# A change to a kernel

A Trainium2 kernel in raw Bass. Each change is traced through the code before it is run; then its result is given, and at the end why.

## The inputs

From the reference program:

~~~python
D_MODEL = 1024
BATCH = 1
SEQ = 512
DEPTH = 2
N_MIXERS = 2
ROPE_THETA = 500000.0
RMS_EPS = 1e-6
Q_BLOCK = 128
MLA_HEADS = 16
MLA_NOPE = 128
MLA_ROPE = 64
MLA_V = 128
MLA_QK = MLA_NOPE + MLA_ROPE
MLA_Q_LORA = 384
MLA_KV_LORA = 256
MLA_IN = MLA_Q_LORA + MLA_KV_LORA + MLA_ROPE + MLA_HEADS * MLA_V
NSA_HEADS = 16
NSA_GROUPS = 4
NSA_HPG = NSA_HEADS // NSA_GROUPS
NSA_DK = 96
NSA_DV = 64
NSA_ROT = NSA_DK // 4
CMP_LEN = 32
CMP_STRIDE = 16
SEL_LEN = 64
N_SELECT = 16
WINDOW = 512
NSA_Q_BLOCK = 64
SEL_FORCE = 1e4
NSA_SIZES = (NSA_HEADS * NSA_DK,
             NSA_GROUPS * NSA_DK, NSA_GROUPS * NSA_DV,
             NSA_GROUPS * NSA_DK, NSA_GROUPS * NSA_DV,
             NSA_GROUPS * NSA_DK, NSA_GROUPS * NSA_DV,
             3 * NSA_HEADS, NSA_HEADS * NSA_DV)
NSA_IN = sum(NSA_SIZES)
kernel_name = "hybrid_mla_nsa_gated_trunk"
_drawn_inputs = setup_inputs
def setup_inputs(seed: int = 0) -> dict:
    key = jax.random.key(seed)
    k = jax.random.split(key, 24)
    n_mla = (DEPTH + N_MIXERS - 1) // N_MIXERS
    n_nsa = (DEPTH + N_MIXERS - 2) // N_MIXERS
    def dense(kk, shape):
        return jax.random.normal(kk, shape, jnp.float32) * shape[-2] ** -0.5
    def gain(kk, shape):
        return 1.0 + 0.05 * jax.random.normal(kk, shape, jnp.float32)
    x = jax.random.normal(k[0], (BATCH, SEQ, D_MODEL), jnp.float32)
    offsets = jax.random.randint(k[1], (BATCH, 1), 0, 1024, dtype=jnp.int32)
    positions = offsets + jnp.arange(SEQ, dtype=jnp.int32)[None, :]
    return {
        "x": x,
        "positions": positions,
        "norm_g": gain(k[2], (DEPTH, D_MODEL)),
        "mla_w_in": dense(k[3], (n_mla, D_MODEL, MLA_IN)),
        "mla_g_cq": gain(k[4], (n_mla, MLA_Q_LORA)),
        "mla_w_uq": dense(k[5], (n_mla, MLA_Q_LORA, MLA_HEADS * MLA_QK)),
        "mla_g_ckv": gain(k[6], (n_mla, MLA_KV_LORA)),
        "mla_w_ukv": dense(k[7], (n_mla, MLA_KV_LORA, MLA_HEADS * (MLA_NOPE + MLA_V))),
        "mla_g_q": gain(k[8], (n_mla, MLA_QK)),
        "mla_g_k": gain(k[9], (n_mla, MLA_QK)),
        "mla_w_out": dense(k[10], (n_mla, MLA_HEADS * MLA_V, D_MODEL)),
        "nsa_w_in": dense(k[11], (n_nsa, D_MODEL, NSA_IN)),
        "nsa_g_q": gain(k[12], (n_nsa, NSA_DK)),
        "nsa_g_k": gain(k[13], (n_nsa, 3, NSA_DK)),
        "nsa_pe_k": 0.02 * jax.random.normal(k[14], (n_nsa, CMP_LEN, NSA_DK), jnp.float32),
        "nsa_w1_k": dense(k[15], (n_nsa, CMP_LEN * NSA_DK, NSA_DK)),
        "nsa_w2_k": dense(k[16], (n_nsa, NSA_DK, NSA_DK)),
        "nsa_pe_v": 0.02 * jax.random.normal(k[17], (n_nsa, CMP_LEN, NSA_DV), jnp.float32),
        "nsa_w1_v": dense(k[18], (n_nsa, CMP_LEN * NSA_DV, NSA_DV)),
        "nsa_w2_v": dense(k[19], (n_nsa, NSA_DV, NSA_DV)),
        "nsa_w_out": dense(k[20], (n_nsa, NSA_HEADS * NSA_DV, D_MODEL)),
    }
def setup_inputs(seed=0):
    import zlib
    import numpy as np
    out = dict(_drawn_inputs(seed))
    spreads = {}
    factors = {'norm_g': 3.798,
     'mla_g_cq': 8.0,
     'mla_g_ckv': 7.961,
     'mla_g_q': 8.0,
     'mla_g_k': 8.0,
     'nsa_g_q': 8.0,
     'nsa_g_k': 8.0,
     'nsa_pe_k': 8.0,
     'nsa_pe_v': 64.0}
    for name, (base, spread) in spreads.items():
        noise = np.random.default_rng([zlib.crc32(name.encode()), seed]).standard_normal(out[name].shape)
        drawn = base * np.exp(spread * noise) if base else spread * noise
        out[name] = __import__('jax').numpy.asarray(drawn.astype(out[name].dtype))
    for name, factor in factors.items():
        out[name] = (out[name] * factor).astype(out[name].dtype)
    return out
~~~

## The kernel

This version passes the check below. Parts that the changes do not touch are left out, as marked.

~~~python
from contextlib import ExitStack
import numpy as np
import concourse.bass as bass
from concourse import mybir
F32 = mybir.dt.float32
F32R = mybir.dt.float32r
BF16 = mybir.dt.bfloat16
I32 = mybir.dt.int32
ACT = mybir.ActivationFunctionType
ALU = mybir.AluOpType
AX = mybir.AxisListType
P = 128
SEQ, DM = 512, 1024
NT = SEQ // P
# ... lines 15 to 18 left out
H = 16
NOPE, ROPE, DV0 = 128, 64, 128
QK = NOPE + ROPE
HQK = QK // 2
CQ, CKV = 384, 256
KQ, KKV = CQ // P, CKV // P
CC = CQ + CKV + ROPE
ZZ = H * DV0
HALF0 = ROPE // 2
WQ, WKV = QK, NOPE + DV0
G, HPG, DK, DV = 4, 4, 96, 64
# ... lines 30 to 34 left out
QW = H * DK
KVW = 3 * G * (DK + DV)
KC, VC, KS, VS, KW, VW = 0, 384, 640, 1024, 1280, 1664
GW = 3 * H
Z1 = H * DV
FREQS = HALF0 + HALF1
KP = 4
CW = 512
# ... lines 43 to 47 left out
class Order:
    def __init__(self, eng, sem):
        self.eng, self.sem, self.n, self.base = eng, sem, 0, 0
    def link(self, ins):
        ins.then_inc(self.sem, 1)
        self.n += 1
        self.eng.wait_ge(self.sem, self.base + self.n)
# ... lines 55 to 64 left out
def trunk(nc, x, positions, inv_freq, norm_g, mla_w_in, mla_g_cq, mla_w_uq, mla_g_ckv, mla_w_ukv,
          mla_g_q, mla_g_k, mla_w_out, nsa_w_in, nsa_g_q, nsa_g_k, nsa_pe_k, nsa_w1_k, nsa_w2_k,
          nsa_pe_v, nsa_w1_v, nsa_w2_v, nsa_w_out, out):
    with ExitStack() as whole:
        names = set()
        def sem(name):
            assert name not in names
            names.add(name)
            return whole.enter_context(nc.semaphore(name))
        def sb(ctx, name, shape, dt=F32):
            return ctx.enter_context(nc.sbuf_tensor(name, shape, dt))
        keep = lambda name, shape, dt=F32: sb(whole, name, shape, dt)
        whole.enter_context(nc.allow_non_contiguous_dma(reason="gains and positions are short"))
        bank = [whole.enter_context(nc.psum_tensor(f"bank{b}", [P, 512], F32)) for b in range(8)]
        x_sb = keep("x_sb", [P, NT, DM])
        ident = keep("ident", [P, P])
        identb = keep("identb", [P, P], BF16)
        causal = keep("causal", [P, P], BF16)
        cmask = keep("cmask", [P, NT, NC])
        zeros = keep("zeros", [P, NT * NC])
        minus_half = keep("minus_half", [P, 16])
        tcos = keep("tcos", [P, NT + 1, FREQS])
        tsin = keep("tsin", [P, NT + 1, FREQS])
        g_x = keep("g_x", [P, 2, DM // P])
        g_c = keep("g_c", [P, KQ + KKV])
        gq0 = keep("gq0", [P, QK])
        gk0 = keep("gk0", [P, QK])
# ... lines 92 to 105 stand in the diff
                plan.append((w, col0, width, chunks, what, kt // KP, piece_base[0], acc_base[0]))
# ... lines 107 to 155 stand in the diff
                        for j in range(ppc):
                            pe.wait_ge(w_lo_made, p0 + c * ppc + j + 1)
                            for t in range(NT):
                                a = a0 + c * NT + t
                                if j == 0 and (not isinstance(a, int) or a >= NT):
                                    pe.wait_ge(acc_free, a - NT + 1)
                                for k in range(KP):
                                    kt = j * KP + k
                                    tok = slice(t * P, (t + 1) * P)
                                    last = mm3(nc, bank[t][:, 0:width],
                                               (act_hi[:, kt, tok], act_lo[:, kt, tok]),
                                               (w_hi[j % 2][:, k, 0:width], w_lo[j % 2][:, k, 0:width]),
                                               start=kt == 0, stop=kt == ppc * KP - 1)
                                if j == ppc - 1:
                                    last.then_inc(acc_done, 1)
                            nc.tensor.matmul(bank[4][:, 0:P], identb[:, :], identb[:, :], start=True,
                                             stop=True).then_inc(w_used, 1)
                    first = 1 if a0 == 0 else 0
                    if first:
                        chunk(0)
                    if chunks > first:
                        with pe.Fori(first, chunks) as c:
                            chunk(c)
            def evacuation(eng):
                for w, col0, width, chunks, what, ppc, p0, a0 in plan:
                    with eng.Fori(0, chunks) as c:
                        for t in range(NT):
                            eng.wait_ge(acc_done, a0 + c * NT + t + 1)
                            evacuate(what, t, c * width, width, bank[t][:, 0:width]).then_inc(acc_free, 1)
            return load, split_hi, split_lo, products, evacuation
        with ExitStack() as ctx:
# ... lines 187 to 193 left out
            loaded, pos_clear = sem("loaded"), sem("pos_clear")
# ... lines 195 to 198 left out
            def _(sp):
                sp.wait_ge(pos_clear, 1)
                row = lambda ap: ap.rearrange("(a d) -> a d", a=1)
                pieces = [
# ... lines 203 to 206 left out
                    (g_x[:, :, :], norm_g.rearrange("l (k p) -> p l k", p=P)),
                    (g_c[:, 0:KQ], mla_g_cq[0].rearrange("(k p) -> p k", p=P)),
                    (g_c[:, KQ:KQ + KKV], mla_g_ckv[0].rearrange("(k p) -> p k", p=P)),
# ... lines 210 to 212 left out
                ] + [(gk1[:, b, :], row(nsa_g_k[0, b]).to_broadcast([P, DK])) for b in range(3)]
                for dst, src in pieces:
# ... lines 215 to 220 stand in the diff
                o = Order(pool, pool_order)
                nc.gpsimd.memset(pos_i[:, :], 0).then_inc(pos_clear, 1)
# ... lines 223 to 236 left out
            def _(dve):
                o = Order(dve, dve_order)
                dve.wait_ge(loaded, 16 * (12 + NT))
# ... lines 240 to 257 left out
            def _(act):
                act.wait_ge(table_ready, 1)
                nc.scalar.activation(tsin[:, :, :].rearrange("p t f -> p (t f)"), red[:, :], ACT.Sin)
# ... lines 261 to 267 stand in the diff
            ms = sb(ctx, f"ms_{tag}", [P, NT, 2])
            squared, factor, scaled = sem(f"squared_{tag}"), sem(f"factor_{tag}"), sem(f"scaled_{tag}")
# ... lines 270 to 273 left out
            def _(act):
                o = Order(act, act_o)
                for t in range(NT if norm else 0):
# ... lines 277 to 282 stand in the diff
                                         scale=gain[:, k:k + 1] if gain is not None else 1.0
                                         ).then_inc(hi_made, 1)
            @block.gpsimd
            def _(pool):
                o = Order(pool, pool_o)
                for t in range(NT if norm else 0):
                    n = len(norm)
                    pool.wait_ge(act_o, n * (t + 1))
# ... lines 291 to 298 stand in the diff
                    dve.wait_ge(factor, t + 1)
                    for s, (c0, width) in enumerate(norm):
                        last = nc.vector.tensor_scalar(normed[:, t, c0:c0 + width], src[:, t, c0:c0 + width],
                                                       ms[:, t, s:s + 1], None, ALU.mult)
                    last.then_inc(scaled, 1)
                for k in range(kt):
                    dve.wait_ge(hi_made, k + 1)
                    g = gain[:, k:k + 1] if gain is not None else 1.0
                    nc.vector.scalar_tensor_tensor(dst_lo[:, k, :], bank[k % 8][:, :], g,
                                                   dst_hi[:, k, :].bitcast(F32), ALU.mult,
                                                   ALU.subtract).then_inc(lo_made, 1)
            @block.tensor
            def _(pe):
                if norm:
                    pe.wait_ge(scaled, NT)
                for k in range(kt):
                    if k >= 8:
                        pe.wait_ge(lo_made, k - 7)
                    for t in range(NT):
# ... lines 318 to 332 stand in the diff
            @block.tensor
            def _(pe):
                products(pe)
            @block.vector
            def _(dve):
                evacuation(dve)
        with ExitStack() as layer:
            z_sb = sb(layer, "z_sb", [P, NT, ZZ])
            silu_done = sem("silu_done0")
            with ExitStack() as proj:
                c_hi = sb(layer, "c_hi", [P, KQ + KKV, SEQ], F32R)
                c_lo = sb(layer, "c_lo", [P, KQ + KKV, SEQ], F32R)
                kpe_sb = sb(layer, "kpe_sb", [P, NT, ROPE])
                kpe_ms = sb(layer, "kpe_ms", [P, NT, 2])
                c_sb = sb(proj, "c_sb", [P, NT, CC])
                with ExitStack() as ph:
# ... lines 349 to 361 stand in the diff
                    dve_o, kpe_sq = sem("dve_o_pe"), sem("kpe_sq")
                    block = ctx.enter_context(nc.Block())
                    @block.scalar
                    def _(act):
                        for t in range(NT):
                            nc.scalar.activation(junk[:, :], c_sb[:, t, CQ + CKV:CC], ACT.Square,
# ... lines 368 to 370 left out
                        for t in range(NT):
                            nc.scalar.activation(z_sb[:, t, :], z_sb[:, t, :], ACT.Silu).then_inc(silu_done, 1)
                    @block.vector
                    def _(dve):
                        o = Order(dve, dve_o)
                        o.link(nc.vector.memset(kpe_ms[:, :, 0:1], EPS))
                        pe_in = c_sb[:, :, CQ + CKV:CC]
# ... lines 378 to 387 left out
                        nc.vector.tensor_tensor(kpe_sb[:, :, 0:HALF0], rot[:, 0], rot[:, 1], ALU.subtract)
                        nc.vector.tensor_tensor(kpe_sb[:, :, HALF0:ROPE], rot[:, 2], rot[:, 3], ALU.add)
                        nc.vector.tensor_scalar(kpe_ms[:, :, 1:2], kpe_ms[:, :, 1:2], EPS, None, ALU.add)
                with ExitStack() as ctx:
# ... lines 392 to 400 stand in the diff
                sq_junk = sb(ctx, "sq_junk", [P, QK + NOPE])
                ms = sb(ctx, "ms_qk", [P, NT, 2])
# ... lines 403 to 419 left out
                wq_of = lambda w, k: w[:, k * WQ:(k + 1) * WQ]
                wkv_of = lambda w, k: w[:, KQ * WQ + k * WKV:KQ * WQ + (k + 1) * WKV]
                block = ctx.enter_context(nc.Block())
                def positive(v):
                    return not isinstance(v, int) or v > 0
                @block.sync
                def _(sp):
                    def load(n):
                        if positive(n):
                            sp.wait_ge(wh_ready, n)
                        sp.dma_start(wh_raw[:, 0:KQ * WQ].rearrange("p (k c) -> p k c", k=KQ),
                                     mla_w_uq[0].rearrange("(k p) c -> p k c", p=P)[:, :, bass.ds(n * WQ, WQ)]
                                     ).then_inc(wh_landed, 16)
                        sp.dma_start(wh_raw[:, KQ * WQ:].rearrange("p (k c) -> p k c", k=KKV),
                                     mla_w_ukv[0].rearrange("(k p) c -> p k c", p=P)[:, :, bass.ds(n * WKV, WKV)]
                                     ).then_inc(wh_landed, 16)
# ... lines 436 to 445 left out
                def _(pe):
# ... lines 447 to 460 left out
                    def turn(n, t):
# ... lines 462 to 465 left out
                        for part in range(4):
                            src = (qn, kn)[part // 2][:, t, (part % 2) * HQK:(part % 2 + 1) * HQK]
                            last = nc.tensor.transpose(x_bank[t % 2][0:HQK, part * P:(part + 1) * P], src, ident[:, :])
                        last.then_inc(x_done, 1)
                    def scores(h, a, i):
# ... lines 471 to 473 left out
                        dst = score_bank[i % 2]
# ... lines 475 to 517 left out
                def _(act):
                    def split_weights(n, a):
# ... lines 520 to 522 left out
                        nc.scalar.activation(wh_hi[a][:, :], wh_raw[:, :], ACT.Copy).then_inc(wh_hi_made, 1)
                    def stats(n, t):
# ... lines 525 to 527 left out
                        src = p_bank[t % 2]
# ... lines 529 to 532 left out
                        nc.scalar.activation(v_all[:, t, bass.ds(n * DV0, DV0)], src[:, QK + NOPE:QK + NOPE + DV0],
                                             ACT.Copy).then_inc(v_out, 1)
                    def high(n, a, t):
                        act.wait_ge(x_done, 4 * n + t + 1)
                        nc.scalar.activation(qkT_hi[a][:, :, t * P:(t + 1) * P],
                                             x_bank[t % 2][0:HQK, :].rearrange("p (a t) -> p a t", a=4),
                                             ACT.Copy).then_inc(x_hi, 1)
# ... lines 540 to 545 left out
                    def probs_out(h, i):
                        act.wait_ge(t_done, 4 * h + i + 1)
                        nc.scalar.activation(probT[:, i % 2, 0:(i + 1) * P], pt_bank[:, 0:(i + 1) * P],
                                             ACT.Copy).then_inc(pt_ready, 1)
# ... lines 550 to 570 left out
                def _(pool):
# ... lines 572 to 600 left out
                def _(dve):
                    o = Order(dve, dve_sem)
                    def split_weights(n, a):
                        dve.wait_ge(wh_hi_made, n + 1)
                        nc.vector.tensor_tensor(wh_lo[a][:, :], wh_raw[:, :], wh_hi[a][:, :].bitcast(F32),
                                                ALU.subtract).then_inc(wh_ready, 1)
                    def scale(n, t):
                        dve.wait_ge(v_out, 4 * n + t + 1)
                        dve.wait_ge(factors, 4 * n + t + 1)
                        src = p_bank[t % 2]
# ... lines 611 to 615 left out
                    def low(n, a, t):
                        dve.wait_ge(x_hi, 4 * n + t + 1)
                        at = slice(t * P, (t + 1) * P)
                        nc.vector.tensor_tensor(qkT_lo[a][:, :, at],
                                                x_bank[t % 2][0:HQK, :].rearrange("p (a t) -> p a t", a=4),
                                                qkT_hi[a][:, :, at].bitcast(F32), ALU.subtract).then_inc(x_free, 1)
# ... lines 622 to 629 left out
                    def gate(h, a, i):
                        o.link(nc.vector.reciprocal(rinv[:, i:i + 1], rowsum[:, a, i:i + 1]))
                        dve.wait_ge(pv_done, 4 * h + i + 1)
                        at = z_sb[:, i, bass.ds(h * DV0, DV0)]
# ... lines 634 to 660 left out
                    for t in range(NT):
                        low(0, 0, t)
                        scale(1, t)
                    with dve.Fori(0, H - 4, 2) as h:
# ... lines 665 to 669 left out
                        step(h, h % 2, h + 1 < H, h + 2 < H)
            with ExitStack() as ph:
# ... lines 672 to 689 stand in the diff
            with ExitStack() as ph:
                h_hi = sb(ph, "h1_hi", [P, DM // P, SEQ], F32R)
                h_lo = sb(ph, "h1_lo", [P, DM // P, SEQ], F32R)
                with ExitStack() as ctx:
# ... lines 694 to 708 stand in the diff
                    w1 = sb(ctx, "w1", [DK, LCMP, DK])
                    w1v = w1[:, :, :].rearrange("d l e -> d (l e)")[0:DV, 0:LCMP * DV].rearrange("d (l e) -> d l e", e=DV)
# ... lines 711 to 717 left out
                    for t in range(NT):
                        for b, c0 in ((1, KS), (2, KW)):
                            item.append((kv[:, t, c0:c0 + G * DK], gk1[:, b, :], t, P))
                    for t in range(NT):
                        for c0 in range(0, QW, G * DK):
                            item.append((qs[:, t, c0:c0 + G * DK], gq1[:, :], t, P))
                    KCMP = 16
# ... lines 725 to 730 left out
                    hidden, hid_clear, kc_hi, gate_act, cmp_out = (sem(n) for n in (
                        "hidden", "hid_clear", "kc_hi", "gate_act", "cmp_out"))
# ... lines 733 to 738 stand in the diff
                    T_KC, T_PE, T_HIDK, T_VC, T_HIDV, T_CMP, T_KCT = 4, 5, 6, 10, 11, 12, 13
# ... lines 740 to 760 stand in the diff
                            for t in range(NT):
                                last = nc.tensor.transpose(bank[b][0:width, t * P:(t + 1) * P],
                                                           kv[:, t, c0 + g * width:c0 + (g + 1) * width], ident[:, :])
# ... lines 764 to 813 left out
                        slot = 0
                        for c in range(CHUNKS):
                            for j in range(2):
                                pe.wait_ge(w_lo_made, p0 + 2 * c + j + 1)
                                for t in range(NT):
                                    if j == 0 and c > 0:
                                        pe.wait_ge(acc_free, a0 + NT * (c - 1) + t + 1)
                                    tok = slice(t * P, (t + 1) * P)
                                    for k in range(KP):
                                        kt = j * KP + k
                                        last = mm3(nc, bank[t][:, :], (h_hi[:, kt, tok], h_lo[:, kt, tok]),
                                                   (w_hi[j][:, k, :], w_lo[j][:, k, :]),
                                                   start=kt == 0, stop=kt == DM // P - 1)
                                    if j:
                                        last.then_inc(acc_done, 1)
                                    elif t == NT - 1:
                                        last.then_inc(w_used, 1)
                                    if slot in beside:
                                        beside[slot]()
                                    slot += 1
                                if j:
                                    nc.tensor.matmul(bank[5][0:1, 0:2], identb[:, 0:1], identb[:, 0:2], start=True,
                                                     stop=True).then_inc(w_used, 1)
# ... lines 837 to 846 stand in the diff
                            if n == KCMP:
                                act.wait_ge(cmp_out, 1)
                            src, _, _, rows = item[n]
                            nc.scalar.activation(sq[n % 2][0:rows, :], src, ACT.Square).then_inc(squared, 1)
                        def silu_z(c, t):
# ... lines 852 to 858 stand in the diff
                            square(n)
                        high(2)
                        for n in range(6, 9):
# ... lines 862 to 865 left out
                        high(3)
                        act.wait_ge(hid_clear, 1)
                        for hid, bi, d, b, t_at, c_at in ((hidk, biask, DK, 6, T_HIDK, C_BIASK),
# ... lines 869 to 871 left out
                            nc.scalar.activation(hid[:, :, 0:NCMP],
                                                 bank[b][0:d, 0:G * NCMP].rearrange("p (g n) -> p g n", g=G),
# ... lines 874 to 879 stand in the diff
                        nc.scalar.activation(kcT_hi[:, :, :], bank[7][0:DK, 0:G * NC].rearrange("p (g n) -> p g n", g=G),
                                             ACT.Copy).then_inc(kc_hi, 1)
                    @block.gpsimd
# ... lines 883 to 897 stand in the diff
                        for n in range(6):
                            factor(n)
                        low(2)
                        for n in range(6, 12):
                            factor(n)
# ... lines 903 to 908 stand in the diff
                        def average(n):
                            rows = item[n][3]
                            dve.wait_ge(squared, n + 1)
                            nc.vector.tensor_reduce(mean[0:rows, n, :], sq[n % 2][0:rows, :].rearrange("p (g d) -> p g d", g=G),
                                                    AX.X, ALU.add).then_inc(averaged, 1)
                        def norm_rotate(n):
                            src, gain, t, rows = item[n]
                            dve.wait_ge(factor1, n + 1)
                            for g in range(G):
                                x = src[:, g * DK:(g + 1) * DK]
                                last = nc.vector.scalar_tensor_tensor(x, x, mean[0:rows, n, g:g + 1], gain[0:rows],
                                                                      ALU.mult, ALU.mult)
                            o.link(last)
                            x = src.rearrange("p (g d) -> p g d", g=G)
                            x1, x2 = x[:, :, 0:HALF1], x[:, :, HALF1:ROT]
                            cos = tcos[0:rows, t, HALF0:FREQS].unsqueeze(1).to_broadcast([rows, G, HALF1])
                            sin = tsin[0:rows, t, HALF0:FREQS].unsqueeze(1).to_broadcast([rows, G, HALF1])
                            ro = [rot[0:rows, a] for a in range(4)]
# ... lines 927 to 930 left out
                            nc.vector.tensor_tensor(x1, ro[0], ro[1], ALU.subtract)
                            nc.vector.tensor_tensor(x2, ro[2], ro[3], ALU.add).then_inc(normed1, 1)
                            dve.wait_ge(normed1, n + 1)
                        def copy_out(dst, b, rows, c0=0, c1=512):
                            nc.vector.tensor_copy(dst, bank[b][0:rows, c0:c1]).then_inc(copied1, 1)
# ... lines 936 to 957 left out
                        before = {2: copies_k, 8: bias_k, 10: copies_v, 13: bias_v, KCMP: compressed}
# ... lines 959 to 973 left out
            with ExitStack() as ctx:
# ... lines 975 to 978 left out
                def _(sp):
                    sp.wait_ge(clear, 1)
                    for i in range(NT):
                        sp.dma_start(v_diag[i * NC:(i + 1) * NC, :, i, :], vcmp[:, :, :]).then_inc(spread, 16)
                    sp.wait_ge(spread, 16 * NT)
                @block.gpsimd
                def _(pool):
                    nc.gpsimd.memset(v_diag[:, :, :, :], 0.0).then_inc(clear, 1)
                @block.tensor
                def _(pe):
                    for u in range(2 * G):
                        c0, g = (KS, KW)[u // G], u % G
# ... lines 991 to 995 left out
                def _(act):
                    for u in range(2 * G):
                        act.wait_ge(kt_turned, u + 1)
                        nc.scalar.activation(kT_hi[:, u // G, u % G, :], bank[u][0:DK, :], ACT.Copy).then_inc(kt_hi, 1)
                @block.vector
                def _(dve):
                    for u in range(2 * G):
                        dve.wait_ge(kt_hi, u + 1)
                        nc.vector.tensor_tensor(kT_lo[:, u // G, u % G, :], bank[u][0:DK, :],
                                                kT_hi[:, u // G, u % G, :].bitcast(F32), ALU.subtract).then_inc(kt_lo, 1)
            with ExitStack() as ctx:
# ... lines 1007 to 1046 left out
                def _(pe):
# ... lines 1048 to 1053 left out
                    def scores(h, a, u):
                        i, b = UNITS[u]
                        tok, keys = slice(i * P, (i + 1) * P), (i + 1) * P
                        dst = score_bank[u % 3]
# ... lines 1058 to 1073 left out
                    def values(h, a, u):
# ... lines 1075 to 1081 left out
                        for j in range(i + 1):
                            c0 = (VS, VW)[b]
# ... lines 1084 to 1124 left out
                def _(act):
                    def high(n, a):
                        act.wait_ge(x_done, n + 1)
                        nc.scalar.activation(qT_hi[a][:, :], c_bank[0:DK, :], ACT.Copy).then_inc(x_hi, 1)
# ... lines 1129 to 1134 left out
                    def step(h, a, prev, nxt):
                        for k in range(U):
                            if k < U - 2:
                                exponential(h, a, k + 2)
                            if k in by_act:
                                act.wait_ge(t_done, U * h + k + 1)
                                nc.scalar.activation(probT[:, k % 2, 0:keys_of(k)], pt_bank[k % 2][:, 0:keys_of(k)],
                                                     ACT.Copy).then_inc(pt_ready_act, 1)
# ... lines 1143 to 1155 left out
                def _(pool):
                    o = Order(pool, pool_s)
                    def stage(n):
                        nc.gpsimd.tensor_copy(q_stage[:, :, :], qs[:, :, bass.ds(n * DK, DK)]).then_inc(q_staged, 1)
                    def mix(h):
# ... lines 1161 to 1163 left out
                        at = z_sb[:, :, bass.ds(h * DV, DV)]
                        nc.gpsimd.tensor_tensor(at, o_c[:, :, :], at, ALU.mult).then_inc(mixed, 1)
# ... lines 1166 to 1178 left out
                def _(dve):
                    o = Order(dve, dve_s)
                    def low(n, a):
                        dve.wait_ge(x_hi, n + 1)
                        nc.vector.tensor_tensor(qT_lo[a][:, :], c_bank[0:DK, :], qT_hi[a][:, :].bitcast(F32),
                                                ALU.subtract).then_inc(q_ready, 1)
# ... lines 1185 to 1200 left out
                    def step(h, a, prev, nxt):
                        o.base, o.n = 7 * h, 0
                        for k in range(U):
                            if k < U - 2:
                                maximum(h, a, k + 2)
                            if k == 0:
# ... lines 1207 to 1213 left out
                                nc.vector.tensor_tensor(c_s[:, :, :], c_s[:, :, :],
                                                        c_max[:, :].unsqueeze(2).to_broadcast([P, NT, NC]),
                                                        ALU.subtract).then_inc(c_shift, 1)
# ... lines 1217 to 1248 left out
                    low(0, 0)
# ... lines 1250 to 1254 left out
            mixer.close()
            with ExitStack() as ph:
                o_hi = sb(ph, "o1_hi", [P, Z1 // P, SEQ], F32R)
                o_lo = sb(ph, "o1_lo", [P, Z1 // P, SEQ], F32R)
                with ExitStack() as ctx:
                    transpose_block(ctx, "o1", z_sb, Z1 // P, None, o_hi, o_lo)
                with ExitStack() as ctx:
# ... lines 1262 to 1268 stand in the diff
                    @block.sync
                    def _(sp):
                        for t in range(NT):
                            sp.dma_start(out[0, t * P:(t + 1) * P, :], x_sb[:, t, :]).then_inc(stored, 16)
                        sp.wait_ge(stored, 16 * NT)
_INS = ["x", "positions", "inv_freq", "norm_g", "mla_w_in", "mla_g_cq", "mla_w_uq", "mla_g_ckv", "mla_w_ukv",
        "mla_g_q", "mla_g_k", "mla_w_out", "nsa_w_in", "nsa_g_q", "nsa_g_k", "nsa_pe_k", "nsa_w1_k",
        "nsa_w2_k", "nsa_pe_v", "nsa_w1_v", "nsa_w2_v", "nsa_w_out"]
def kernel(**inputs):
# ... lines 1278 to 1283 left out
    for name in _INS:
        a = np.ascontiguousarray(inputs[name])
        arrays[f"in_{name}"] = a
        args.append(nc.dram_tensor(f"in_{name}", a.shape, mybir.dt.from_np(a.dtype), kind="ExternalInput").ap())
    out = nc.dram_tensor("out_0", (1, SEQ, DM), F32, kind="ExternalOutput").ap()
# ... lines 1289 to 1291 left out
~~~

## The check

Each version is built for the chip and then run in the instruction-level simulator with its race detector on. The run must end, and the outputs must be finite and agree with the reference within bounds. A version can fail by a data race, a semaphore race, a deadlock, NaN or inf, wrong values, a read of memory that it has not written, or a refusal by the build. The simulator fills memory that was never written with NaN and refuses most reads of bytes that still belong to an earlier tile.

## Change 1, to the kernel above

~~~diff
--- before.py
+++ after.py
@@ -92,14 +92,30 @@
         gq1 = keep("gq1", [P, DK])
         gk1 = keep("gk1", [P, 3, DK])
         w_raw = [keep(f"w_raw{s}", [P, KP, CW]) for s in range(2)]
+        w_hi = [keep(f"w_hi{s}", [P, KP, CW], F32R) for s in range(2)]
+        w_lo = [keep(f"w_lo{s}", [P, KP, CW], F32R) for s in range(2)]
         w_landed = [sem(f"w_landed{s}") for s in range(2)]
         w_hi_made, w_lo_made, w_used = sem("w_hi_made"), sem("w_lo_made"), sem("w_used")
         acc_done, acc_free = sem("acc_done"), sem("acc_free")
         piece_base, acc_base = [0], [0]
-        def stream(ctx, loops, act_hi, act_lo, evacuate):
-            at = piece_base[0]
-            w_hi = [sb(ctx, f"w_hi{s}_{at}", [P, KP, CW], F32R) for s in range(2)]
-            w_lo = [sb(ctx, f"w_lo{s}_{at}", [P, KP, CW], F32R) for s in range(2)]
+        def load_piece(sp, g, slot, src):
+            if not isinstance(g, int) or g >= 2:
+                sp.wait_ge(w_lo_made, g - 1)
+            sp.dma_start(w_raw[slot][:, :, 0:src.shape[2]], src).then_inc(w_landed[slot], 16)
+        def hi_piece(act, g, slot, round_, width):
+            act.wait_ge(w_landed[slot], (round_ + 1) * 16)
+            if not isinstance(g, int) or g >= 2:
+                act.wait_ge(w_used, g - 1)
+            nc.scalar.activation(w_hi[slot][:, :, 0:width], w_raw[slot][:, :, 0:width],
+                                 ACT.Copy).then_inc(w_hi_made, 1)
+        def lo_piece(pool, g, slot, width):
+            pool.wait_ge(w_hi_made, g + 1)
+            nc.gpsimd.tensor_tensor(w_lo[slot][:, :, 0:width], w_raw[slot][:, :, 0:width],
+                                    w_hi[slot][:, :, 0:width].bitcast(F32), ALU.subtract).then_inc(w_lo_made, 1)
+        def first_pieces(w, col0, width):
+            rows = w.rearrange("(k p) c -> p k c", p=P)
+            return [rows[:, j * KP:(j + 1) * KP, col0:col0 + width] for j in range(2)]
+        def stream(ctx, loops, act_hi, act_lo, evacuate, loaded, split, ahead):
             plan = []
             for w, col0, width, chunks, what in loops:
                 kt = w.shape[0] // P
@@ -107,49 +123,40 @@
                 piece_base[0] += kt // KP * chunks
                 acc_base[0] += NT * chunks
             assert piece_base[0] % 2 == 0
+            next0 = piece_base[0]
+            def pieces(eng, skip, do):
+                for n, entry in enumerate(plan):
+                    chunks, ppc = entry[3], entry[5]
+                    if n == 0:
+                        for j in range(skip, ppc):
+                            do(entry, 0, j)
+                    if chunks > (n == 0):
+                        with eng.Fori(int(n == 0), chunks) as c:
+                            for j in range(ppc):
+                                do(entry, c, j)
             def load(sp):
-                for w, col0, width, chunks, what, ppc, p0, a0 in plan:
+                def one(entry, c, j):
+                    w, col0, width, chunks, what, ppc, p0, a0 = entry
                     rows = w.rearrange("(k p) c -> p k c", p=P)
-                    def chunk(c):
-                        for j in range(ppc):
-                            g = p0 + c * ppc + j
-                            if not isinstance(g, int) or g >= 2:
-                                sp.wait_ge(w_lo_made, g - 1)
-                            sp.dma_start(w_raw[j % 2][:, :, 0:width],
-                                         rows[:, j * KP:(j + 1) * KP, bass.ds(col0 + c * width, width)]
-                                         ).then_inc(w_landed[j % 2], 16)
-                    first = 1 if p0 == 0 else 0
-                    if first:
-                        chunk(0)
-                    if chunks > first:
-                        with sp.Fori(first, chunks) as c:
-                            chunk(c)
-            def split_hi(act, extra):
-                for w, col0, width, chunks, what, ppc, p0, a0 in plan:
-                    def chunk(c):
-                        for j in range(ppc):
-                            g = p0 + c * ppc + j
-                            act.wait_ge(w_landed[j % 2], (p0 // 2 + c * (ppc // 2) + j // 2 + 1) * 16)
-                            if not isinstance(g, int) or g >= 2:
-                                act.wait_ge(w_used, g - 1)
-                            nc.scalar.activation(w_hi[j % 2][:, :, 0:width], w_raw[j % 2][:, :, 0:width],
-                                                 ACT.Copy).then_inc(w_hi_made, 1)
-                            if j == 0:
-                                extra(act, what, c, a0, width)
-                    first = 1 if p0 == 0 else 0
-                    if first:
-                        chunk(0)
-                    if chunks > first:
-                        with act.Fori(first, chunks) as c:
-                            chunk(c)
+                    load_piece(sp, p0 + c * ppc + j, j % 2,
+                               rows[:, j * KP:(j + 1) * KP, bass.ds(col0 + c * width, width)])
+                pieces(sp, loaded, one)
+                for j, src in enumerate(ahead[0]):
+                    load_piece(sp, next0 + j, j, src)
+            def split_hi(act):
+                def one(entry, c, j):
+                    w, col0, width, chunks, what, ppc, p0, a0 = entry
+                    hi_piece(act, p0 + c * ppc + j, j % 2, p0 // 2 + c * (ppc // 2) + j // 2, width)
+                pieces(act, split, one)
+                for j in range(ahead[1]):
+                    hi_piece(act, next0 + j, j, next0 // 2, ahead[0][j].shape[2])
             def split_lo(pool):
-                for w, col0, width, chunks, what, ppc, p0, a0 in plan:
-                    with pool.Fori(0, chunks) as c:
-                        for j in range(ppc):
-                            pool.wait_ge(w_hi_made, p0 + c * ppc + j + 1)
-                            nc.gpsimd.tensor_tensor(
-                                w_lo[j % 2][:, :, 0:width], w_raw[j % 2][:, :, 0:width],
-                                w_hi[j % 2][:, :, 0:width].bitcast(F32), ALU.subtract).then_inc(w_lo_made, 1)
+                def one(entry, c, j):
+                    w, col0, width, chunks, what, ppc, p0, a0 = entry
+                    lo_piece(pool, p0 + c * ppc + j, j % 2, width)
+                pieces(pool, split, one)
+                for j in range(ahead[1]):
+                    lo_piece(pool, next0 + j, j, ahead[0][j].shape[2])
             def products(pe):
                 for w, col0, width, chunks, what, ppc, p0, a0 in plan:
                     def chunk(c):
@@ -215,6 +222,8 @@
                     sp.dma_start(dst, src).then_inc(loaded, 16)
                 for t in range(NT):
                     sp.dma_start(x_sb[:, t, :], x[0, t * P:(t + 1) * P, :]).then_inc(loaded, 16)
+                for j, src in enumerate(first_pieces(mla_w_in[0], 0, CC // 2)):
+                    load_piece(sp, j, j, src)
                 sp.wait_ge(loaded, 16 * (len(pieces) + NT))
             @block.gpsimd
             def _(pool):
@@ -261,7 +270,7 @@
                 nc.scalar.activation(tcos[:, :, :].rearrange("p t f -> p (t f)"), quarter[:, :],
                                      ACT.Sin).then_inc(tables_done, 1)
                 act.wait_ge(tables_done, 1)
-        def transpose_block(ctx, tag, src, kt, gain, dst_hi, dst_lo, norm=None, before=None):
+        def transpose_block(ctx, tag, src, kt, gain, dst_hi, dst_lo, norm=None, piece=None):
             norm = norm or []
             normed = sb(ctx, f"normed_{tag}", [P, NT, kt * P]) if norm else src
             junk = sb(ctx, f"junk_{tag}", [P, DM if norm else 2])
@@ -277,6 +286,8 @@
                     for s, (c0, width) in enumerate(norm):
                         o.link(nc.scalar.activation(junk[:, 0:width], src[:, t, c0:c0 + width], ACT.Square,
                                                     scale=float(width) ** -0.5, accum_out=ms[:, t, s:s + 1]))
+                if piece:
+                    hi_piece(act, piece_base[0], 0, piece_base[0] // 2, piece)
                 for k in range(kt):
                     act.wait_ge(turned, k + 1)
                     nc.scalar.activation(dst_hi[:, k, :], bank[k % 8][:, :], ACT.Copy,
@@ -291,8 +302,8 @@
                     o.link(nc.gpsimd.tensor_scalar(ms[:, t, 0:n], ms[:, t, 0:n], EPS, None, ALU.add))
                     nc.gpsimd.tensor_tensor(ms[:, t, 0:n], ms[:, t, 0:n], minus_half[:, 0:n],
                                             ALU.pow).then_inc(factor, 1)
-                if before:
-                    before(pool)
+                if piece:
+                    lo_piece(pool, piece_base[0], 0, piece)
             @block.vector
             def _(dve):
                 for t in range(NT if norm else 0):
@@ -318,15 +329,16 @@
                         last = nc.tensor.transpose(bank[k % 8][:, t * P:(t + 1) * P],
                                                    normed[:, t, k * P:(k + 1) * P], ident[:, :])
                     last.then_inc(turned, 1)
-        def run_stream(ctx, loops, act_hi, act_lo, evacuate, evac_engine):
-            load, split_hi, split_lo, products, evacuation = stream(ctx, loops, act_hi, act_lo, evacuate)
+        def run_stream(ctx, loops, act_hi, act_lo, evacuate, loaded=2, split=1, ahead=((), 0)):
+            load, split_hi, split_lo, products, evacuation = stream(
+                ctx, loops, act_hi, act_lo, evacuate, loaded, split, ahead)
             block = ctx.enter_context(nc.Block())
             @block.sync
             def _(sp):
                 load(sp)
             @block.scalar
             def _(act):
-                split_hi(act, lambda *a: None)
+                split_hi(act)
             @block.gpsimd
             def _(pool):
                 split_lo(pool)
@@ -349,13 +361,15 @@
                     h_hi = sb(ph, "h_hi", [P, DM // P, SEQ], F32R)
                     h_lo = sb(ph, "h_lo", [P, DM // P, SEQ], F32R)
                     with ExitStack() as ctx:
-                        transpose_block(ctx, "x0", x_sb, DM // P, g_x[:, 0, :], h_hi, h_lo, norm=[(0, DM)])
+                        transpose_block(ctx, "x0", x_sb, DM // P, g_x[:, 0, :], h_hi, h_lo, norm=[(0, DM)],
+                                        piece=CC // 2)
                     with ExitStack() as ctx:
                         def evacuate(what, t, c0, width, acc):
                             dst = {"c": c_sb, "z": z_sb}[what]
                             return nc.vector.tensor_copy(dst[:, t, bass.ds(c0, width)], acc)
                         run_stream(ctx, [(mla_w_in[0], 0, CC // 2, 2, "c"), (mla_w_in[0], CC, CW, ZZ // CW, "z")],
-                                   h_hi, h_lo, evacuate, "dve")
+                                   h_hi, h_lo, evacuate,
+                                   ahead=(first_pieces(mla_w_out[0], 0, CW)[0:1], 0))
                 with ExitStack() as ctx:
                     rot = sb(ctx, "rot0", [P, 4, NT, HALF0])
                     junk = sb(ctx, "junk_pe", [P, ROPE])
@@ -392,9 +406,8 @@
                     transpose_block(ctx, "c", c_sb, KQ + KKV, g_c, c_hi, c_lo, norm=[(0, CQ), (CQ, CKV)])
             with ExitStack() as ctx:
                 v_all = sb(ctx, "v_all", [P, NT, ZZ])
-                wh_raw = sb(ctx, "wh_raw", [P, KQ * WQ + KKV * WKV])
-                wh_hi = [sb(ctx, f"wh_hi{a}", [P, KQ * WQ + KKV * WKV], F32R) for a in range(2)]
-                wh_lo = [sb(ctx, f"wh_lo{a}", [P, KQ * WQ + KKV * WKV], F32R) for a in range(2)]
+                head_w = lambda b: b[:, :, :].rearrange("p k c -> p (k c)")[:, 0:KQ * WQ + KKV * WKV]
+                wh_raw, wh_hi, wh_lo = head_w(w_raw[1]), [head_w(b) for b in w_hi], [head_w(b) for b in w_lo]
                 qn = sb(ctx, "qn", [P, NT, QK])
                 kn = sb(ctx, "kn", [P, NT, QK])
                 rot = sb(ctx, "rotq", [P, 4, 2, HALF0])
@@ -672,18 +685,19 @@
                 o_hi = sb(ph, "o_hi", [P, ZZ // P, SEQ], F32R)
                 o_lo = sb(ph, "o_lo", [P, ZZ // P, SEQ], F32R)
                 with ExitStack() as ctx:
-                    transpose_block(ctx, "o0", z_sb, ZZ // P, None, o_hi, o_lo)
+                    transpose_block(ctx, "o0", z_sb, ZZ // P, None, o_hi, o_lo, piece=CW)
                 with ExitStack() as ctx:
                     def evacuate(what, t, c0, width, acc):
                         at = x_sb[:, t, bass.ds(c0, width)]
                         return nc.vector.tensor_tensor(at, acc, at, ALU.add)
-                    run_stream(ctx, [(mla_w_out[0], 0, CW, DM // CW, "x")], o_hi, o_lo, evacuate, "dve")
+                    run_stream(ctx, [(mla_w_out[0], 0, CW, DM // CW, "x")], o_hi, o_lo, evacuate, loaded=1,
+                               ahead=(first_pieces(nsa_w_in[0], 0, CW), 1))
         with ExitStack() as layer:
             z_sb = sb(layer, "z1_sb", [P, NT, Z1])
             mixer = ExitStack()
             qs = sb(mixer, "qs", [P, NT, QW])
-            kv = sb(mixer, "kv", [P, NT, KVW])
-            gates = sb(mixer, "gates", [P, NT, GW])
+            kv = sb(mixer, "kv", [P, NT, KVW + GW])
+            gates = kv[:, :, KVW:KVW + GW]
             kcT_hi = sb(mixer, "kcT_hi", [DK, G, NC], F32R)
             kcT_lo = sb(mixer, "kcT_lo", [DK, G, NC], F32R)
             vcmp = sb(mixer, "vcmp", [NC, G, DV])
@@ -694,15 +708,12 @@
                     transpose_block(ctx, "x1", x_sb, DM // P, g_x[:, 1, :], h_hi, h_lo, norm=[(0, DM)])
                 with ExitStack() as ctx:
                     def evacuate(what, t, c0, width, acc):
-                        dst = {"q": qs, "kv": kv, "g": gates}[what]
+                        dst = {"q": qs, "kv": kv}[what]
                         return nc.vector.tensor_copy(dst[:, t, bass.ds(c0, width)], acc)
-                    w = nsa_w_in[0]
-                    run_stream(ctx, [(w, 0, CW, QW // CW, "q"), (w, QW, G * DK, KVW // (G * DK), "kv"),
-                                     (w, QW + KVW, GW, 1, "g")],
-                               h_hi, h_lo, evacuate, "dve")
+                    run_stream(ctx, [(nsa_w_in[0], 0, CW, QW // CW, "q"),
+                                     (nsa_w_in[0], QW, (KVW + GW) // 4, 4, "kv")], h_hi, h_lo, evacuate,
+                               ahead=(first_pieces(nsa_w_in[0], QW + KVW + GW, CW), 1))
                 with ExitStack() as ctx:
-                    w_hi = [sb(ctx, f"w_hi{s}_z", [P, KP, CW], F32R) for s in range(2)]
-                    w_lo = [sb(ctx, f"w_lo{s}_z", [P, KP, CW], F32R) for s in range(2)]
                     sq = [sb(ctx, f"sq1_{s}", [P, G * DK]) for s in range(2)]
                     rot = sb(ctx, "rot1", [P, 4, G, HALF1])
                     ct = sb(ctx, "ct", [DK, G, SEQ])
@@ -733,6 +744,7 @@
                     p0, a0 = piece_base[0], acc_base[0]
                     CHUNKS = Z1 // CW
                     piece_base[0] += 2 * CHUNKS
+                    next0 = piece_base[0]
                     acc_base[0] += NT * CHUNKS
                     wz = nsa_w_in[0].rearrange("(k p) c -> p k c", p=P)
                     block = ctx.enter_context(nc.Block())
@@ -740,21 +752,17 @@
                     C_KC, C_PE, C_BIASK, C_VC, C_BIASV = 4, 5, 6, 10, 11
                     @block.sync
                     def _(sp):
-                        def load(g):
-                            sp.wait_ge(w_lo_made, p0 + g - 1)
-                            c0 = QW + KVW + GW + g // 2 * CW
-                            sp.dma_start(w_raw[g % 2][:, :, :], wz[:, g % 2 * KP:(g % 2 + 1) * KP, c0:c0 + CW]
-                                         ).then_inc(w_landed[g % 2], 16)
-                        load(0)
-                        load(1)
                         sp.dma_start(w1[:, :, :], nsa_w1_k[0].rearrange("(l d) e -> d l e", d=DK)).then_inc(w1_in, 16)
                         for dst, src in ((w2k[:, :], nsa_w2_k[0]), (w2v[:, :], nsa_w2_v[0]),
                                          (pek[:, :], nsa_pe_k[0]), (pev[:, :], nsa_pe_v[0])):
                             sp.dma_start(dst, src).then_inc(small_in, 16)
-                        load(2)
-                        load(3)
+                        for g in range(2, 2 * CHUNKS):
+                            c0 = QW + KVW + GW + g // 2 * CW
+                            load_piece(sp, p0 + g, g % 2, wz[:, g % 2 * KP:(g % 2 + 1) * KP, c0:c0 + CW])
                         sp.wait_ge(turned1, T_HIDK)
                         sp.dma_start(w1v, nsa_w1_v[0].rearrange("(l d) e -> d l e", d=DV)).then_inc(w1_in, 16)
+                        for j, src in enumerate(first_pieces(nsa_w_out[0], 0, CW)):
+                            load_piece(sp, next0 + j, j, src)
                     @block.tensor
                     def _(pe):
                         def turn_c(c0, width, g, b):
@@ -837,10 +845,7 @@
                     @block.scalar
                     def _(act):
                         def high(g):
-                            act.wait_ge(w_landed[g % 2], ((p0 + g) // 2 + 1) * 16)
-                            act.wait_ge(w_used, p0 + g - 1)
-                            nc.scalar.activation(w_hi[g % 2][:, :, :], w_raw[g % 2][:, :, :],
-                                                 ACT.Copy).then_inc(w_hi_made, 1)
+                            hi_piece(act, p0 + g, g % 2, (p0 + g) // 2, CW)
                         def square(n):
                             if n >= 2:
                                 act.wait_ge(averaged, n - 1)
@@ -852,7 +857,6 @@
                             act.wait_ge(acc_done, a0 + NT * c + t + 1)
                             nc.scalar.activation(z_sb[:, t, c * CW:(c + 1) * CW], bank[t][:, :],
                                                  ACT.Silu).then_inc(acc_free, 1)
-                        high(0)
                         high(1)
                         nc.scalar.activation(gates[:, :, :], gates[:, :, :], ACT.Tanh, scale=0.5).then_inc(gate_act, 1)
                         for n in range(6):
@@ -874,6 +878,7 @@
                                                  ACT.Silu, bias=bi[:, 0:1]).then_inc(hidden, 1)
                         for n in range(9 + NT, len(item)):
                             square(n)
+                        high(4)
                         for t in range(NT):
                             silu_z(1, t)
                         act.wait_ge(turned1, T_KCT)
@@ -883,15 +888,12 @@
                     def _(pool):
                         o = Order(pool, pool_s)
                         def low(g):
-                            pool.wait_ge(w_hi_made, p0 + g + 1)
-                            nc.gpsimd.tensor_tensor(w_lo[g % 2][:, :, :], w_raw[g % 2][:, :, :],
-                                                    w_hi[g % 2][:, :, :].bitcast(F32), ALU.subtract).then_inc(w_lo_made, 1)
+                            lo_piece(pool, p0 + g, g % 2, CW)
                         def factor(n):
                             pool.wait_ge(averaged, n + 1)
                             m = mean[0:item[n][3], n, :]
                             o.link(nc.gpsimd.tensor_scalar(m, m, 1.0 / DK, EPS, ALU.mult, ALU.add))
                             nc.gpsimd.tensor_tensor(m, m, minus_half[0:item[n][3], 0:G], ALU.pow).then_inc(factor1, 1)
-                        low(0)
                         low(1)
                         nc.gpsimd.memset(hidk[:, :, :], 0.0)
                         nc.gpsimd.memset(hidv[:, :, :], 0.0).then_inc(hid_clear, 1)
@@ -903,6 +905,7 @@
                         low(3)
                         for n in range(12, len(item)):
                             factor(n)
+                        low(4)
                     @block.vector
                     def _(dve):
                         o = Order(dve, dve_s)
@@ -1262,7 +1265,7 @@
                     def evacuate(what, t, c0, width, acc):
                         at = x_sb[:, t, bass.ds(c0, width)]
                         return nc.vector.tensor_tensor(at, acc, at, ALU.add)
-                    run_stream(ctx, [(nsa_w_out[0], 0, CW, DM // CW, "x")], o_hi, o_lo, evacuate, "dve")
+                    run_stream(ctx, [(nsa_w_out[0], 0, CW, DM // CW, "x")], o_hi, o_lo, evacuate)
                 with ExitStack() as ctx:
                     stored = sem("stored")
                     block = ctx.enter_context(nc.Block())
~~~

### Trace

**Step 1, the hunks.**
- `w_hi`, `w_lo` become `keep` tensors. `load_piece`, `hi_piece`, `lo_piece` and `first_pieces` are new, and `stream` takes `loaded, split, ahead`.
- `load`, `split_hi` and `split_lo` go through `pieces` (skip, then `Fori`), followed by the ahead pieces.
- The setup block loads pieces 0 and 1 of `mla_w_in`.
- `transpose_block`: `before` becomes `piece`, which splits one piece.
- `run_stream` has a new signature. The first stream loads one `mla_w_out` piece ahead.
- MLA heads: `wh_raw`, `wh_hi`, `wh_lo` become views of `w_raw[1]`, `w_hi`, `w_lo`.
- Output stream 0: `piece=CW`, `loaded=1`, ahead two loaded and one split.
- `gates` becomes columns 1920:1968 of `kv`. The kv loop is four chunks of 492 columns.
- z block: pieces 34 and 35 come preloaded. `high(0)` and `low(0)` go, `high(4)` and `low(4)` arrive, and two `nsa_w_out` loads are added.
- The last stream uses the defaults.

**Step 2, piece numbers.** Stream one: 1024 rows, `ppc` = 2, 2+4 chunks, pieces 0..11. Output 0: 2048 rows, `ppc` = 4, 2 chunks, pieces 12..19. NSA input: 3+4 chunks, pieces 20..33. z: 34..37. Output 1: 38..41. Every base is even, so slot parity holds.

**Step 3, stream one.** Is each piece loaded and split exactly once? Setup issues g=0,1 without a wait. The x0 block runs `hi_piece(act, 0, 0, 0, 352)`, waiting for `w_landed[0]` >= 16, and `lo_piece` waits for `w_hi_made` >= 1. In `pieces(sp, 2, ...)`, `range(2, 2)` is empty and `Fori(1, 2)` loads 2 and 3. The z entry runs c=0..3, g=4..11. The split has skip 1: piece 1, then 2..11. A middle trip, g=6: `w_lo_made` >= 5 means pieces 0..4 are split, so slot 0 is free; the landed wait is (2+1*1+0+1)*16 = 64, the fourth load of slot 0 (0,2,4,6). Last, g=11: (2+3+0+1)*16 = 96, the sixth of slot 1. Nothing is doubled or skipped.

**Step 4, the ahead load and the head views.** Piece 12 waits for `w_lo_made` >= 11, so piece 10 has left `w_raw[0]`. The load may be in flight through the whole head phase. Does a head tensor touch those bytes? `wh_raw` is `head_w(w_raw[1])`, the other slot. `wh_hi` and `wh_lo` use `w_hi` and `w_lo`, and `ahead=(..., 0)` leaves no split piece in them. Width: 3*192 + 2*256 = 1088 of 2048 columns, contiguous after the rearrange. Dtypes stay F32R, so `.bitcast(F32)` and the PE operands are of the same kind as before. Piece 11's readers sit in an earlier Block. The view is disjoint from the flying DMA.

**Step 5, output 0.** `hi_piece(12, 0, round 6)` waits for `w_landed[0]` >= 112: six loads (0..10) plus piece 12 make seven. `w_used` >= 11 is met by 12. It overwrites head weights after the head Block. In the stream, skip=1 loads 13, 14, 15. Piece 13 waits for `w_lo_made` >= 12, and its hi waits for `w_landed[1]` >= 112, the seventh load of slot 1. Piece 14: round 6+0+1 = 7, 128, the eighth of slot 0. Piece 19 (c=1, j=3): round 6+2+1 = 9, 160, the tenth of slot 1. Ahead: 20 waits for lo >= 19, and 21 for lo >= 20. The hi of 20 waits for landed[0] >= 176 (eleven loads) and `w_used` >= 19, so piece 18 has been consumed. PE only needs pieces up to 19 for that, so no cycle forms.

**Step 6, NSA input.** With `split=1`, piece 21 has round 10, 176 on slot 1, which is right. q runs 22..25 and kv 26..33. Is 492 legal? 4*492 = 1968 = 1920+48, and one bank holds 512 fp32 columns. The Trainium skill limits a matmul output to one bank. The weight order in `NSA_SIZES` puts the 48 gate columns directly after the three k/v pairs, so `kv[:, t, c*492...]` receives them at 1920. `acc_base` goes 24, 32, 60; PE increments and evacuations are both 4*7 = 28, so the counts agree.

**Step 7, gates as a view.** The Tanh reads and writes [128, 4, 48] with row pitch 1968. PE and the `norm_rotate` of VectorE work in the same block on `kv` columns below 1920, so they share no bytes with the Tanh. Every byte is written by the fourth kv chunk. The uses in the attention block are in left-out lines; slicing the view gives the same shape as the old tensor.

**Step 8, z block.** p0=34. Ahead pieces 34, 35 were loaded and 34 split: its landed wait is 18*16, with 17 earlier loads of slot 0 plus this one. `high(1)`: round 17, `w_used` >= 34, total 34. Loads: 36 waits for lo >= 35, already reached; 37 for lo >= 36, which is `low(1)`. Then 38 waits for lo >= 37 and 39 for lo >= 38, from `low(2)` and `low(3)`. They stand after the `T_HIDK` wait, and nothing later on SP is needed by PE.

Does `high(4)` close a cycle? It waits for `w_landed[0]` >= 320 (20 loads: 0..38) and `w_used` >= 37, meaning piece 36 is consumed. The next instruction on ACT, `silu_z(1, 0)`, already needs `acc_done` from c=1, j=1, which PE reaches only after piece 36. So PE needed nothing behind this point before, and the new wait is weaker. Load 38 depends on `low(2)`, placed before factor 6 on Pool. The placement of `silu_z(0, t)` is left out; the split `range(9 + NT, ...)` suggests it comes earlier, but that is not printed. `low(4)` is last on Pool, after every factor that VectorE waits for. No cycle is visible.

**Step 9, last stream.** Piece 38 is already split. 39: round 19, 320, the twentieth load of slot 1; `w_used` >= 38 holds. 40 waits for lo >= 39. c=1 gives rounds 20. `ahead=((), 0)` adds nothing.

**Step 10, leftovers.** `before=` and the trailing `"dve"` arguments have no printed caller left. In-flight DMAs on one `w_landed` semaphore: a slot's next load always waits for its previous split, hence its full 16. The skill warns against sharing a semaphore between two in flight; here only one is.

**Step 11, space.** Permanent: about 39,796 bytes plus 32,768 = 72,564. The z block held those 32 KiB already, so it does not grow. x0: about 191,400. o0: about 192,400. x1: 147,060 + 32,768 + 20,480, about 200,300. The skill gives about 208 KiB usable (212,992). The MLA head phase grows by 32,768 - 21,760 = 11,008: the printed tensors give about 168,100, plus four [96, 4, 512] transposed tensors, 200,900, with the probability buffers unprinted. NSA attention grows by the full 32 KiB, to a base near 147,000 plus kT and `v_diag`, about 184,000, with the rest unprinted. Neither total can be formed; both plausibly fit, and this is the residual doubt.

**Step 12, weighing.** No race, miscount or cycle was found. The riskiest new access is the DMA of piece 12 into `w_raw[0]` flying beside the head weights; `head_w(w_raw[1])` closes it, with the 112 wait in `hi_piece`. What remains is a refusal for space in the two attention phases. The forecast is a pass.

Verdict before the run: it passes the check (chance of passing: 80 in 100).

### Result

The version passed the check.

## Why change 1 passed

A near version deadlocked:

~~~text
DeadlockException: Deadlock detected!
simulate(): machine quiescent with 30 timeline(s) still parked — deadlock:
  core 0 I-4141: parked on SemWait { wait: SyncWait { sync_type: semaphore, id: 103, ant_name: Some("w_lo_made"), wait_mode: sem_ge_imm, wait_value: Some(38), wait_reg: None }, receive_overhead_ns: 0 }
  core 0 I-4336: parked on SemWait { wait: SyncWait { sync_type: semaphore, id: 173, ant_name: Some("w1_in"), wait_mode: sem_ge_imm, wait_value: Some(32), wait_reg: None }, receive_overhead_ns: 12 }
[cut]
~~~

From that version to this one:

~~~diff
--- before.py
+++ after.py
@@ -760,8 +760,8 @@
                             c0 = QW + KVW + GW + g // 2 * CW
                             load_piece(sp, p0 + g, g % 2, wz[:, g % 2 * KP:(g % 2 + 1) * KP, c0:c0 + CW])
+                        sp.wait_ge(turned1, T_HIDK)
+                        sp.dma_start(w1v, nsa_w1_v[0].rearrange("(l d) e -> d l e", d=DV)).then_inc(w1_in, 16)
                         for j, src in enumerate(first_pieces(nsa_w_out[0], 0, CW)):
                             load_piece(sp, next0 + j, j, src)
-                        sp.wait_ge(turned1, T_HIDK)
-                        sp.dma_start(w1v, nsa_w1_v[0].rearrange("(l d) e -> d l e", d=DV)).then_inc(w1_in, 16)
                     @block.tensor
                     def _(pe):
~~~

The fragile place is the SP queue of the z block. SP issues in program order, so a parked wait holds back every later DMA. `load_piece(sp, next0 + j, j, src)` with `next0` = 38 waits for `w_lo_made` >= 37, then for >= 38 at piece 39. The value 38 needs piece 37 split, which is `low(3)` on Pool, behind `high(3)` on ACT and behind factors 6 to 11.

In the near version both loads stood before the `w1v` DMA. The message fits that order: one instruction is parked on `w_lo_made` >= 38, the value that the piece 39 load waits for (PE waits for the same value before its products of piece 37), and another on `w1_in` >= 32, which needs the second `w1_in` increment of 16, from `w1v`. The second waiter is likely PE. It cannot go on to work that ACT needs for `high(3)`, and through it Pool for `low(3)`, so the circle closes. The exact links between are in lines left out.

Here `sp.wait_ge(turned1, T_HIDK)` and the `w1v` DMA come first. `w1_in` can reach 32 with piece 37 unsplit, and the ahead loads are last on SP. The deciding rule, in-order waiting on one queue, shows in the code's order and the message; the Trainium skill also gives each engine its own instruction stream.

The trace in hindsight. Step 8 decided it: the ahead loads "stand after the `T_HIDK` wait, and nothing later on SP is needed by PE". It did not say that the opposite order hangs, and step 12 ranked the flying piece 12 load as the riskiest access instead.



Step 8 guessed at the place of `silu_z(0, t)` ("suggests it comes earlier"), and its finding on cycles rests partly on left-out PE, ACT and VectorE lines. Step 11 could not form the totals of the two attention phases. The pass settles both doubts for the build and the simulator: the space fits and this order ends. A run on the chip is not run.

To carry over. When prefetch loads that wait on a later stage's semaphore are added to an in-order DMA queue, check that every load which that stage needs, directly or through other engines, is issued ahead of them.
